# A change to a kernel

A Trainium2 kernel in Tile. Each change is traced through the code before it is run; then its result is given, and at the end why.

## The inputs

From the reference program:

~~~python
D_MODEL = 1024
BATCH = 1
SEQ = 512
DEPTH = 2
DEC_BATCH = 1
DEC_SEQ = 64
PAST_LEN = 512
CHUNK = 64
Q_BLOCK = 128
SB_HEADS = 4
SB_HD = 64
SB_W = SB_HEADS * SB_HD
GLA_HEADS = 4
GLA_DK = 32
GLA_DV = 64
GLA_QK_W = GLA_HEADS * GLA_DK
GLA_W = GLA_HEADS * GLA_DV
GLA_GATE_RANK = 16
GLA_TAU = 16.0
GLA_BLOCK = 16
MLA_HEADS = 8
MLA_Q_LORA = 256
MLA_KV_LORA = 128
MLA_NOPE = 64
MLA_ROPE = 32
MLA_V = 64
MLA_W = MLA_HEADS * MLA_V
ROPE_THETA = 10000.0
MIX_W = SB_W + GLA_W + MLA_W
N_IN = 3 * SB_W + 2 * GLA_QK_W + 2 * GLA_W + GLA_GATE_RANK + MLA_Q_LORA + MLA_KV_LORA + MLA_ROPE
MEM_LEN = 256
MEM_HEADS = 4
MEM_HD = 128
MEM_W = MEM_HEADS * MEM_HD
D_FF = -(-8 * D_MODEL // (3 * 256)) * 256
NORM_EPS = 1e-6
kernel_name = 'hybrid_sb_gla_mla_stream_step'
~~~

The reference program's inputs, by name, type and shape:

~~~text
x_prompt: float32 [1, 512, 1024]
x_sample: float32 [1, 64, 1024]
mem_prompt: float32 [1, 256, 1024]
cache_sb_k: float32 [2, 1, 512, 4, 64]
cache_sb_v: float32 [2, 1, 512, 4, 64]
state_gla: float32 [2, 1, 4, 32, 64]
cache_mla_latent: float32 [2, 1, 512, 128]
cache_mla_krope: float32 [2, 1, 512, 32]
cache_mem_k: float32 [2, 1, 256, 4, 128]
cache_mem_v: float32 [2, 1, 256, 4, 128]
g_mix_norm: float32 [2, 1024]
w_in: float32 [2, 1024, 1968]
w_gla_gate: float32 [2, 16, 128]
b_gla_gate: float32 [2, 128]
g_gla_out: float32 [2, 64]
g_sb_out: float32 [2, 64]
g_cq: float32 [2, 256]
w_uq: float32 [2, 256, 768]
g_qn: float32 [2, 64]
g_qr: float32 [2, 32]
g_kr: float32 [2, 32]
g_ckv: float32 [2, 128]
w_ukv: float32 [2, 128, 1024]
g_kn: float32 [2, 64]
g_mla_out: float32 [2, 64]
w_out: float32 [2, 1024, 1024]
g_cross_norm: float32 [2, 1024]
g_mem_norm: float32 [2, 1024]
w_cq: float32 [2, 1024, 512]
w_ck: float32 [2, 1024, 512]
w_cv: float32 [2, 1024, 512]
g_cqn: float32 [2, 128]
g_ckn: float32 [2, 128]
w_co: float32 [2, 512, 1024]
g_ffn_norm: float32 [2, 1024]
w_gate: float32 [2, 1024, 2816]
w_up: float32 [2, 1024, 2816]
w_down: float32 [2, 2816, 1024]
~~~

## The kernel

This version passes the check below. Parts that the changes do not touch are left out, as marked.

~~~python
from contextlib import ExitStack
import numpy as np
import concourse.bass as bass
import concourse.tile as tile
from concourse import mybir
from concourse.masks import make_identity
from concourse._compat import with_exitstack
F32 = mybir.dt.float32
F32R = mybir.dt.float32r
U32 = mybir.dt.uint32
AF = mybir.ActivationFunctionType
ALU = mybir.AluOpType
AX = mybir.AxisListType
DEPTH = 2
D = 1024
NP = 512
NS = 64
T = NP + NS
PAST = 512
HF = T // 2
KD = D // 128
D_FF = 2816
MEM = 256
EPS = 1e-6
TILES = [(0, 128), (128, 128), (256, 128), (384, 128), (512, 64)]
BIGN = 2304
MLA_SCALE = 96 ** -0.5
MEM_SCALE = 128 ** -0.5
GLA_SCALE = 32 ** -0.5
FFN_GROUPS = [(0, 3), (3, 3), (6, 3), (9, 2)]
@with_exitstack
def tile_hybrid(ctx, tc, ins, outs):
    nc = tc.nc
    I = ins
    (y_p, y_s, o_kp, o_vp, o_sp, o_latp, o_krp, o_mk, o_mv, o_ks, o_vs, o_ss, o_lats, o_krs) = outs
    const = ctx.enter_context(tc.tile_pool(name="const", bufs=1))
    wp = ctx.enter_context(tc.tile_pool(name="wp", bufs=2))
    bp = ctx.enter_context(tc.tile_pool(name="bp", bufs=12))
    up = ctx.enter_context(tc.tile_pool(name="up", bufs=3))
    sp = ctx.enter_context(tc.tile_pool(name="sp", bufs=8))
    pp = ctx.enter_context(tc.tile_pool(name="pp", bufs=1, space=bass.MemoryType.PSUM))
    uid = [0]
    phase = ["in"]
    UB = {"u": 3, "j": 2, "kp": 2, "sg": 2, "R": 1, "oS": 2}
    WB = {"wH": 3, "wL": 3}
    PB = {"D": 3, "S": 2, "T": 2, "O": 1}
    def nm(s):
        uid[0] += 1
        return f"{phase[0]}.{s}_{uid[0]}"
    def big(dt=F32, name="b"):
        return bp.tile([128, BIGN], dt, tag="big", name=nm(name))
    def big4(dt=F32, name="b"):
        return big(dt, name).rearrange("p (a t) -> p a t", t=T)
    def u(tag="u", name=None):
        return up.tile([128, T], F32, tag=tag, name=nm(name or tag), bufs=UB[tag])
    def pt4(name="pt"):
        return up.tile([128, 1024], F32, tag="pt", name=nm(name), bufs=2)
    def small(n, tag="s"):
        return sp.tile([128, 8], F32, tag=tag, name=nm(tag), bufs=8 if tag == "s" else 1)[:, :n]
    def small4():
        return sp.tile([128, 128], F32, tag="s4", name=nm("s4"), bufs=2)
    def ps_(tag):
        return pp.tile([128, 512], F32, tag=tag, name=nm(tag), bufs=PB[tag])
    def cst(shape, name, dt=F32):
        return const.tile(shape, dt, tag=name, name=name)
    TABLES = {AF.Ln: "natural_log_exp_and_others", AF.Exp: "natural_log_exp_and_others",
              AF.Sigmoid: "sigmoid_and_others", AF.Silu: "silu_and_others"}
    held = {"set": None, "load": None, "users": []}
    def behind(ins, earlier):
        tc.add_manual_dep(ins, earlier.name,
                          mybir.DependencyInfo(mybir.DependencyClass.NoSync, mybir.DependencyReason.DATA),
                          reason="one table set at a time")
    def act(out, in_, func, **kw):
        name = TABLES.get(func)
        if name is not None and name != held["set"]:
            load = nc.scalar.preload_act_table_set(name).ins
            for i in held["users"]:
                behind(load, i)
            held.update(set=name, load=load, users=[load])
        ins = nc.scalar.activation(out, in_, func, **kw).ins
        if name is not None:
            behind(ins, held["load"])
            held["users"].append(ins)
    def copyA(out, in_, scale=None):
        if scale is None:
            act(out, in_, AF.Copy)
        else:
            act(out, in_, AF.Identity, scale=scale)
    def tt(out, a, b, op, eng=None):
        (eng or nc.vector).tensor_tensor(out, a, b, op=op)
    def stt(out, a, s, b, op0, op1):
        nc.vector.scalar_tensor_tensor(out, a, s, b, op0=op0, op1=op1)
    MUL, ADD, SUB = ALU.mult, ALU.add, ALU.subtract
    X = const.tile([128, KD, T], F32, tag="X", name="X")
# ... lines 95 to 103 left out
    bd64 = cst([128, 128], "bd64")
# ... lines 105 to 109 left out
    eps1 = cst([128, 1], "eps1")
# ... lines 111 to 125 left out
    rC = cst([128, 5, 16], "rC")
    rS = cst([128, 5, 32], "rS")
    for tab, src in ((rC, I["rope_cos"][:, 0:16]), (rS, I["rope_sin"])):
        nc.sync.dma_start(tab[:, 0:4, :], src[0:512].rearrange("(t p) c -> p t c", p=128))
        nc.sync.dma_start(tab[0:64, 4, :], src[512:576])
    grow = u("u", "grow")[0:84, 0:128]
    nc.vector.memset(grow, 1.0)
    for r0, g in ((0, "g_mix_norm"), (16, "g_cross_norm"), (32, "g_ffn_norm"), (48, "g_mem_norm")):
# ... lines 134 to 137 left out
    for r0, g in ((72, "g_sb_out"), (74, "g_gla_out"), (76, "g_mla_out")):
# ... lines 139 to 141 left out
    nc.sync.dma_start(grow[80:82, 0:64], I["g_kn"])
    gT = cst([128, 84], "gT")
    ps = ps_("T")
    nc.tensor.transpose(ps[:, 0:84], grow, ident[0:84, 0:84])
    nc.vector.tensor_copy(gT, ps[:, 0:84])
    nc.vector.tensor_tensor(gT[:, 78:80], gT[:, 78:80], gT[:, 80:82], op=ALU.mult)
    def layer_gains(l):
        g = up.tile([128, 192], F32, tag="gb", name=nm("gb"), bufs=1)
        c = 0
        for name, n in (("g_ckv", 128), ("g_kr", 32), ("g_qr", 32)):
            nc.sync.dma_start(g[:, c:c + n], I[name][l:l + 1, :].broadcast_to([128, n]))
            c += n
        return g
    def rstd_small(ss, inv_n):
        nc.vector.tensor_scalar(ss, ss, inv_n, EPS, op0=MUL, op1=ADD)
        rows, n = ss.shape[0], ss.shape[1]
        nc.gpsimd.tensor_tensor(ss, ss, mhalf[0:rows, 0:n], op=ALU.pow)
    def rstd_act(ss, inv_n):
        act(ss, ss, AF.Ln, scale=inv_n, bias=eps1[0:ss.shape[0]])
        act(ss, ss, AF.Exp, scale=-0.5)
    def load_w(src, kt, n, src2=None, by="m"):
        n1 = n
        if src2 is not None:
            n += src2.shape[1]
        raw = wp.tile([128, 2048], F32, tag="wraw", name=nm("wraw"), bufs=2)[:, :kt * n].rearrange("p (k n) -> p k n", n=n)
        nc.sync.dma_start(raw[:, :, 0:n1], src.rearrange("(k p) n -> p k n", p=128))
        if src2 is not None:
            nc.sync.dma_start(raw[:, :, n1:n], src2.rearrange("(k p) n -> p k n", p=128))
        parts = []
        if by == "m":
            pc = min(n, 1024 // kt // 128 * 128)
            cuts = [(slice(0, kt), slice(c, min(c + pc, n))) for c in range(0, n, pc)]
        else:
            pk = min(kt, 1024 // n)
            cuts = [(slice(k, min(k + pk, kt)), slice(0, n)) for k in range(0, kt, pk)]
        for ks, cs in cuts:
            nk, ncol = ks.stop - ks.start, cs.stop - cs.start
            H, L = (wp.tile([128, 1024], F32R, tag=tag, name=nm(tag), bufs=WB[tag])[:, 0:nk * ncol].rearrange(
                "p (k n) -> p k n", n=ncol) for tag in ("wH", "wL"))
            copyA(H, raw[:, ks, cs])
            tt(L, raw[:, ks, cs], H, SUB)
            parts.append((H, L))
        if by == "m":
            return [lambda k, c0, c1, i=i: parts[c0 // pc][i][:, k, c0 % pc:c0 % pc + c1 - c0] for i in range(2)]
        return [lambda k, c0, c1, i=i: parts[k // pk][i][:, k % pk, c0:c1] for i in range(2)]
    def mm(out, l, r, first=True, last=True):
        nc.tensor.matmul(out, lhsT=l, rhs=r, start=first, stop=last)
    def mm3(out, lH, lL, rH, rL, first, last):
        mm(out, lH, rH, first, False)
        mm(out, lH, rL, False, False)
        mm(out, lL, rH, False, last)
    def tr(out, in_):
        n = in_.shape[0]
        nc.tensor.transpose(out, in_, ident[0:n, 0:n])
    def ws(w, m0, kt, aH, aL, evac):
        wH, wL = w
        for a in range(2):
            cs = slice(a * HF, (a + 1) * HF)
            d = ps_("D")[:, 0:HF]
            for k in range(kt):
                mm3(d, wH(k, m0, m0 + 128), wL(k, m0, m0 + 128), aH(k)[:, cs], aL(k)[:, cs], k == 0, k == kt - 1)
            evac(a, cs, d)
    def split_to(src, H, L):
        copyA(H, src)
        tt(L, src, H, SUB)
    def rstd_bcast(acc, ones, r, scale=1.0):
        for a in range(2):
            cs = slice(a * HF, (a + 1) * HF)
            d = ps_("T")[:, 0:HF]
            mm(d, ones, acc[:, cs])
            act(r[:, cs], d, AF.Ln, scale=scale, bias=eps1)
        act(r, r, AF.Exp, scale=-0.5)
    class XNorm:
        def __init__(self, g0):
            self.g0 = g0
            self.H = [big4(F32R, "hH"), big4(F32R, "hH")]
            self.L = [big4(F32R, "hL"), big4(F32R, "hL")]
            self.acc = None
        def add(self, k):
            g = gT[:, self.g0 + k:self.g0 + k + 1]
            copyA(self.h(k), X[:, k, :], scale=g)
            stt(self.l(k), X[:, k, :], g, self.h(k), MUL, SUB)
            s = u()
            act(s, X[:, k, :], AF.Square)
            if k == 0:
                self.acc = s
            else:
                tt(s, s, self.acc, ADD, nc.gpsimd)
                self.acc = s
            if k == KD - 1:
                self.R = u("R")
                rstd_bcast(self.acc, ones_x, self.R)
        def h(self, k):
            return self.H[k // 4][:, k % 4, :]
        def l(self, k):
            return self.L[k // 4][:, k % 4, :]
    def o_norm(o, ones, gcol, dest=None, extra=None, scale=1.0):
        s = u()
        act(s, o, AF.Square)
        r = u()
        rstd_bcast(s, ones, r, scale)
        if dest is None:
            dest = r
        stt(dest, o, gT[:, gcol:gcol + 1], r, MUL, MUL)
        if extra is not None:
            tt(dest, dest, extra, MUL)
        return dest
    def x_add(k):
        def evac(a, cs, d):
            tt(X[:, k, cs], X[:, k, cs], d, ADD)
        return evac
# ... lines 253 to 262 left out
    def memory_kv(l, out):
        phase[0] = f"mem{l}"
        H = big(F32R, "mH")[:, 0:KD * MEM].rearrange("p (k c) -> p k c", c=MEM)
        L = big(F32R, "mL")[:, 0:KD * MEM].rearrange("p (k c) -> p k c", c=MEM)
# ... lines 267 to 285 left out
        kv = big(name="mkv")
# ... lines 287 to 323 left out
    def layer(l, xn):
        wi = I["w_in"][l]
        gbl = layer_gains(l)
        phase[0] = f"win{l}"
        Rn = small(5, "Rn")
        pt = ps_("T")
        for t, (r0, rn) in enumerate(TILES):
# ... lines 331 to 354 left out
            def ev(a, cs, d):
                tt(qp[0:64, 2 * p, cs], d[0:64], xn.R[0:64, cs], MUL)
                tt(qp[64:128, 2 * p + 1, cs], d[64:128], xn.R[64:128, cs], MUL)
            ws(w, p * 128, KD, xn.h, xn.l, ev)
        def ka1(t, r0, rn, ps):
            kn = u("j")[0:rn, 0:256]
            copyA(kn, ps, scale=Rn[0:rn, t:t + 1])
            dst = o_kp[l, 0, r0:r0 + rn] if t < 4 else o_ks[l, 0]
            nc.sync.dma_start(dst.rearrange("p h d -> p (h d)"), kn)
            return kn
        def ka2(t, r0, rn, kn):
            pt = ps_("T")
            for p in range(2):
                tr(pt[:, p * 128:p * 128 + rn], kn[:, p * 128:(p + 1) * 128])
            nc.vector.tensor_copy(sbk[:, :, r0:r0 + rn], pt[:, 0:256].rearrange("p (a c) -> p a c", c=128)[:, :, 0:rn])
        nat(256, 256, ka1, ka2)
        def va1(t, r0, rn, ps):
            copyA(sbv[0:rn, t, :], ps, scale=Rn[0:rn, t:t + 1])
            dst = o_vp[l, 0, r0:r0 + rn] if t < 4 else o_vs[l, 0]
            nc.sync.dma_start(dst.rearrange("p h d -> p (h d)"), sbv[0:rn, t, :])
# ... lines 375 to 384 left out
        st = {}
        def rest():
            phase[0] = f"win{l}"
            G = st["G"] = big4(name="G")
# ... lines 389 to 395 left out
            def vg1(t, r0, rn, ps):
                copyA(vg[0:rn, t, :], ps, scale=Rn[0:rn, t:t + 1])
# ... lines 398 to 402 left out
            krn = st["krn"] = up.tile([128, 288], F32, tag="krn", name=nm("krn"), bufs=1).rearrange("p (t c) -> p t c", c=32)
            def lat_T(src, rn, c0):
                pt = ps_("D")
                tr(pt[:, 0:rn], src)
                copyA(lat[:, 0, c0:c0 + rn], pt[:, 0:rn])
                tt(lat[:, 1, c0:c0 + rn], pt[:, 0:rn], lat[:, 0, c0:c0 + rn], SUB)
# ... lines 409 to 435 left out
                def ev(a, cs, d):
                    tt(G[:, 2 + p, cs], d, xn.R[:, cs], MUL)
                    s = u()[:, 0:HF]
                    act(s, G[:, 2 + p, cs], AF.Sigmoid)
                    tt(G[:, 2 + p, cs], G[:, 2 + p, cs], s, MUL, nc.gpsimd)
# ... lines 441 to 466 left out
        oSB = []
        def sb():
            for p in range(2):
                oS = u("oS")
                oSB.append(oS)
                for i in range(4):
                    phase[0] = f"sb{l}"
                    n = 128 * (i + 1)
                    PT = pt4("PT").rearrange("p (h c) -> p h c", h=2)
                    for hh in range(2):
                        h = 2 * p + hh
                        ps = ps_("S")[:, 0:n]
                        mm(ps, qp[:, h, i * 128:(i + 1) * 128], sbk[:, p, 0:n])
                        kp = u("kp")[:, 0:n]
                        sg = u("sg")[:, 0:n]
                        act(kp, ps, AF.Sigmoid, scale=-0.125)
                        act(sg, ps, AF.Sigmoid, scale=0.125)
                        for tl, fill in ((kp, 1.0), (sg, 0.0)):
                            nc.gpsimd.affine_select(tl[:, n - 128:n], tl[:, n - 128:n], pattern=[[-1, 128]],
                                                    compare_op=ALU.is_gt, fill=fill, base=0, channel_multiplier=1)
                        nc.vector.tensor_tensor_scan(kp[:, ::-1], kp[:, ::-1], zero1.broadcast_to([128, n]), 1.0,
                                                     op0=MUL, op1=ADD)
                        tt(sg[:, 0:n - 1], sg[:, 0:n - 1], kp[:, 1:n], MUL)
                        pt = ps_("T")[:, 0:n]
                        for j in range(i + 1):
                            tr(pt[:, j * 128:(j + 1) * 128], sg[:, j * 128:(j + 1) * 128])
                        if hh:
                            copyA(PT[:, hh, 0:n], pt)
                        else:
                            nc.vector.tensor_copy(PT[:, hh, 0:n], pt)
                    po = ps_("O")[:, 0:128]
                    for j in range(i + 1):
                        for hh in range(2):
                            h = 2 * p + hh
                            mm(po[hh * 64:hh * 64 + 64, :], sbv[:, j, h * 64:h * 64 + 64],
                               PT[:, hh, j * 128:(j + 1) * 128], j == 0, j == i)
                    copyA(oS[:, i * 128:(i + 1) * 128], po)
                    yield
                phase[0] = f"sb{l}"
                psp = ps_("S")
                psn = ps_("S")[:, 0:64]
                for hh in range(2):
                    q = qp[:, 2 * p + hh, 512:576]
                    mm(psp[hh * 64:hh * 64 + 64, :], q, sbk[:, p, T:T + 512])
                    mm(psn[hh * 64:hh * 64 + 64, :], q, sbk[:, p, 512:576])
                kp = u("kp")
                sg = u("sg")
                for tl, sc in ((kp, -0.125), (sg, 0.125)):
                    act(tl[:, 0:512], psp, AF.Sigmoid, scale=sc)
                    act(tl[:, 512:576], psn, AF.Sigmoid, scale=sc)
                for tl, fill in ((kp, 1.0), (sg, 0.0)):
                    for hh in range(2):
                        nc.gpsimd.affine_select(tl[hh * 64:hh * 64 + 64, 512:576], tl[hh * 64:hh * 64 + 64, 512:576],
                                                pattern=[[-1, 64]], compare_op=ALU.is_gt, fill=fill, base=0,
                                                channel_multiplier=1)
                nc.vector.tensor_tensor_scan(kp[:, ::-1], kp[:, ::-1], zero1.broadcast_to([128, T]), 1.0, op0=MUL, op1=ADD)
                tt(sg[:, 0:T - 1], sg[:, 0:T - 1], kp[:, 1:T], MUL)
                sample_pv(sg, lambda j, h: sbv[:, 5 + j, h * 64:h * 64 + 64],
                          lambda h: sbv[0:64, 4, h * 64:h * 64 + 64], p, oS)
                yield
        def sample_pv(pr, vpast, vnew, p, oS, r0=0):
            PT = pt4("PT")
            pt = ps_("T")
            for j in range(4):
                tr(pt[:, j * 128:(j + 1) * 128], pr[:, j * 128:(j + 1) * 128])
            nc.vector.tensor_copy(PT[:, 0:512], pt)
            pt = ps_("T")
            tr(pt[0:64, 0:128], pr[:, 512:576])
            copyA(PT[r0:r0 + 64, 512:640], pt[0:64, 0:128])
            po = ps_("O")[:, 0:64]
            for j in range(5):
                for hh in range(2):
                    h = 2 * p + hh
                    c = j * 128 + hh * 64
                    if j < 4:
                        mm(po[hh * 64:hh * 64 + 64, :], vpast(j, h), PT[:, c:c + 64], j == 0, False)
                    else:
                        mm(po[hh * 64:hh * 64 + 64, :], vnew(h), PT[r0:r0 + 64, c:c + 64], False, True)
            copyA(oS[:, 512:576], po)
        weave(sb(), 2, rest(), 1)
        mixH, mixL = [big4(F32R, "mixH")], [big4(F32R, "mixL")]
        def mix_put(i, v):
            split_to(v, mixH[i // 4][:, i % 4, :], mixL[i // 4][:, i % 4, :])
        G, vgx, vg, vga, lat, krn, cT = (st[x] for x in ("G", "vgx", "vg", "vga", "lat", "krn", "cT"))
        def gla():
            phase[0] = f"gla{l}"
            wg = small4()[0:16]
            agT = u("j", "agT")[0:16]
            Dp = vgx[:, 1360:1624].rearrange("p (d n) -> p d n", n=33)
            Ds = vgx[:, 1624:1944].rearrange("p (d n) -> p d n", n=5)
            Usf = vgx[:, 1944:2264]
            Us = Usf.rearrange("p (d n) -> p d n", n=5)
            s0 = small4()[:, 0:64]
            la, ed, eb, enb = u("kp", "la"), u("sg", "ed"), u("sg", "eb"), u("j", "enb")
            nc.sync.dma_start(wg, I["w_gla_gate"][l])
            nc.sync.dma_start(s0, I["state_gla"][l, 0].rearrange("h k v -> (h k) v"))
            pt = ps_("T")
            for t, (r0, rn) in enumerate(TILES[:4]):
                tr(pt[0:16, r0:r0 + rn], vga[0:rn, t, :])
            copyA(agT[:, 0:512], pt[0:16, :])
            pt = ps_("T")
            tr(pt[0:16, 0:64], vga[0:64, 4, :])
            copyA(agT[:, 512:576], pt[0:16, 0:64])
            bias = gT[:, 68 + l:69 + l]
            for a in range(2):
                cs = slice(a * HF, (a + 1) * HF)
                d = ps_("T")[:, 0:HF]
                mm(d, wg, agT[:, cs])
                act(la[:, cs], d, AF.Abs, bias=bias)
                nc.vector.tensor_scalar(ed[:, cs], d, bias, 0.0, op0=ADD, op1=ALU.min)
            act(la, la, AF.Exp, scale=-1.0)
            act(la, la, AF.Ln, bias=one1)
            tt(ed, ed, la, SUB)
            b = la
            scanm = u("kp", "scanm")
            nc.gpsimd.memset(scanm, 1.0)
            nc.gpsimd.memset(scanm.rearrange("p (n c) -> p n c", c=16)[:, :, 0:1], 0.0)
            nc.vector.tensor_tensor_scan(b, scanm, ed, 0.0, op0=MUL, op1=ADD)
# ... lines 585 to 603 left out
            U = Uf.rearrange("p (d n) -> p d n", n=33)
# ... lines 605 to 628 left out
            for c in range(8):
                sl = Uf[:, c * 264:(c + 1) * 264]
                nc.vector.tensor_tensor_scan(sl, Dp.rearrange("p d n -> p (d n)"), sl, 0.0, op0=MUL, op1=ADD)
            nc.vector.tensor_tensor_scan(Usf, Ds.rearrange("p d n -> p (d n)"), Usf, 0.0, op0=MUL, op1=ADD)
            sf = small4()
            nc.gpsimd.tensor_copy(sf[:, 0:64], U[:, :, 32])
            nc.gpsimd.tensor_copy(sf[:, 64:128], Us[:, :, 4])
            nc.sync.dma_start(o_sp[l, 0].rearrange("h k v -> (h k) v"), sf[:, 0:64])
            nc.sync.dma_start(o_ss[l, 0].rearrange("h k v -> (h k) v"), sf[:, 64:128])
            oG = [u("oS", "oG"), u("oS", "oG")]
            for t, (r0, rn) in enumerate(TILES):
                phase[0] = f"gla{l}"
                nb = rn // 16
                ps = ps_("S").rearrange("p (h c) -> p h c", c=128)
                mm(ps[0:rn, :, 0:rn], kt[:, r0:r0 + rn], qtx[:, :, r0:r0 + rn])
                at = u()[:, 0:512].rearrange("p (h c) -> p h c", c=128)
                nc.gpsimd.memset(at[0:rn, :, 0:rn], 0.0)
                nc.vector.copy_predicated(at[0:rn, :, 0:rn], trilm[0:rn, 0:rn].unsqueeze(1).broadcast_to([rn, 4, rn]),
                                          ps[0:rn, :, 0:rn])
                po = ps_("O").rearrange("p (h c) -> p h c", c=128)
                for h in range(4):
                    mm(po[0:64, h, 0:rn], vg[0:rn, t, h * 64:h * 64 + 64], at[0:rn, h, 0:rn], h == 0, False)
                for n in range(nb):
                    S = U[:, :, 8 * t + n] if t < 4 else Us[:, :, n]
                    mm(po[0:64, :, 16 * n:16 * n + 16], S, qtx[:, :, r0 + 16 * n:r0 + 16 * n + 16], False, n == nb - 1)
                for p in range(2):
                    copyA(oG[p][0:64, r0:r0 + rn], po[0:64, 2 * p, 0:rn])
                    nc.vector.tensor_copy(oG[p][64:128, r0:r0 + rn], po[0:64, 2 * p + 1, 0:rn])
                yield
            phase[0] = f"gla{l}"
            for p in range(2):
                mix_put(2 + p, o_norm(oG[p], bd64, 74 + l, extra=G[:, 2 + p, :]))
            yield
        qT = [big4(name="qT"), big4(name="qT")]
        def mlaq():
            w = load_w(I["w_uq"][l], 2, 768, by="k")
            late = None
            for t, (r0, rn) in enumerate(TILES):
                for a in range(2):
                    phase[0] = f"mlaq{l}"
                    d = ps_("D")[0:rn, 0:384]
                    for k in range(2):
                        mm3(d, cT[:, k, r0:r0 + rn], cT[:, 2 + k, r0:r0 + rn],
                            w[0](k, a * 384, (a + 1) * 384), w[1](k, a * 384, (a + 1) * 384), k == 0, k == 1)
                    s = small(8)[0:rn]
                    sq = u("j")[0:rn, 0:384]
                    act(sq, d, AF.Square)
                    s3 = sq.rearrange("p (h c) -> p h c", c=96)
                    nc.vector.tensor_reduce(s[:, 0:4], s3[:, :, 0:64], axis=AX.X, op=ADD)
                    nc.vector.tensor_reduce(s[:, 4:8], s3[:, :, 64:96], axis=AX.X, op=ADD)
                    nc.vector.tensor_scalar(s[:, 0:4], s[:, 0:4], 0.5, None, op0=MUL)
                    rstd_act(s, 1.0 / 32)
                    d3 = d.rearrange("p (h c) -> p h c", c=96)
                    q3 = s3
                    qf = q3[:, :, 64:96]
                    tt(qf, d3[:, :, 64:96], s[:, 4:8].unsqueeze(2).broadcast_to([rn, 4, 32]), MUL)
                    tt(qf, qf, gbl[0:rn, 160:192].unsqueeze(1).broadcast_to([rn, 4, 32]), MUL)
                    tt(q3[:, :, 0:64], d3[:, :, 0:64], s[:, 0:4].unsqueeze(2).broadcast_to([rn, 4, 64]), MUL)
                    qs = small4()[0:rn].rearrange("p (h c) -> p h c", c=32)
                    for b in range(2):
                        tt(qs[:, :, b * 16:b * 16 + 16], qf[:, :, (1 - b) * 16:(1 - b) * 16 + 16],
                           rS[0:rn, t, b * 16:b * 16 + 16].unsqueeze(1).broadcast_to([rn, 4, 16]), MUL, nc.gpsimd)
                    for b in range(2):
                        qh = qf[:, :, b * 16:b * 16 + 16]
                        tt(qh, qh, rC[0:rn, t, :].unsqueeze(1).broadcast_to([rn, 4, 16]), MUL)
                    tt(qf, qf, qs, ADD)
                    if late is not None:
                        late()
                    late = lambda r0=r0, rn=rn, a=a, q3=q3: qtr(r0, rn, a, q3)
                    yield
            late()
        def qtr(r0, rn, a, q3):
            pt = ps_("D").rearrange("p (h c) -> p h c", c=128)
            for h in range(4):
                tr(pt[0:96, h, 0:rn], q3[:, h, :])
            copyA(qT[a][0:96, :, r0:r0 + rn], pt[0:96, :, 0:rn], scale=gT[0:96, 78 + l:79 + l])
        wkv = [None]
        def kv_tile(c0, rn, kr, kT, kc, vdst):
            if wkv[0] is None:
                wkv[0] = load_w(I["w_ukv"][l], 1, 1024, by="k")
            w = wkv[0]
            pr = ps_("D")
            tr(pr[0:32, 0:rn], kr)
            for g in range(2):
                dst = kT[g][64:96, :, kc:kc + rn]
                src = pr[0:32, 0:rn].unsqueeze(1).broadcast_to([32, 4, rn])
                if g:
                    nc.vector.tensor_copy(dst, src)
                else:
                    copyA(dst, src)
            ks = []
            for a in range(2):
                d = ps_("D")[0:rn]
                mm3(d, lat[:, 0, c0:c0 + rn], lat[:, 1, c0:c0 + rn],
                    w[0](0, a * 512, (a + 1) * 512), w[1](0, a * 512, (a + 1) * 512), True, True)
                d3 = d.rearrange("p (h c) -> p h c", c=128)
                s = u("j")[0:rn, 0:256].rearrange("p (h c) -> p h c", c=64)
                act(s, d3[:, :, 0:64], AF.Square)
                q = small(4)[0:rn]
                nc.vector.tensor_reduce(q, s, axis=AX.X, op=ADD)
                rstd_act(q, 1.0 / 64)
                tt(s, d3[:, :, 0:64], q.unsqueeze(2).broadcast_to([rn, 4, 64]), MUL)
                vd = vdst[a] if isinstance(vdst, list) else vdst[:, a * 256:(a + 1) * 256]
                copyA(vd.rearrange("p (h c) -> p h c", c=64), d3[:, :, 64:128])
                ks.append(s.rearrange("p h c -> p (h c)"))
            def late():
                for a in range(2):
                    pt = ps_("D").rearrange("p (h c) -> p h c", c=128)
                    for p in range(2):
                        tr(pt[:, p, 0:rn], ks[a][:, p * 128:(p + 1) * 128])
                    copyA(kT[a][0:64, 0:4:2, kc:kc + rn], pt[0:64, 0:2, 0:rn])
                    nc.vector.tensor_copy(kT[a][0:64, 1:4:2, kc:kc + rn], pt[64:128, 0:2, 0:rn])
            return late
        kTp = [big4(name="kTp"), big4(name="kTp")]
        vp = big4(name="vp")
        def kvp():
            late = None
            for t in range(4):
                phase[0] = f"mlak{l}"
                nl = kv_tile(t * 128, 128, krn[:, t, :], kTp, t * 128, vp[:, t, 0:512])
                if late is not None:
                    late()
                late = nl
                yield
            phase[0] = f"mlak{l}"
            late()
            yield
        def chain2(*gs):
            for g in gs:
                yield from g
        def sb_norms():
            phase[0] = f"sb{l}"
            for p in range(2):
                mix_put(p, o_norm(oSB[p], bd64, 72 + l))
            yield
        weave(chain2(sb_norms(), gla()), 1, chain2(mlaq(), kvp()), 1)
        kTs = [big4(name="kTs"), big4(name="kTs")]
        vsb = big(name="vs")
        vs = vsb[:, 0:2048].rearrange("p (t c) -> p t c", c=512)
        def kvs():
            late = None
            for t in range(5):
                phase[0] = f"mlak{l}"
                if t < 4:
                    nl = kv_tile(T + t * 128, 128, krn[:, 5 + t, :], kTs, t * 128, vs[:, t, 0:512])
                else:
                    nl = kv_tile(512, 64, krn[0:64, 4, :], kTs, 512, [vsb[a * 64:a * 64 + 64, 2048:2304] for a in range(2)])
                if late is not None:
                    late()
                late = nl
                yield
            phase[0] = f"mlak{l}"
            late()
            yield
        def softmax(ps, pr, scale, mask=None):
            s = small(3)
            nc.vector.reduce_max(s[:, 0:1], ps, axis=AX.X)
            nc.vector.tensor_scalar(s[:, 1:2], s[:, 0:1], -scale, None, op0=MUL)
            act(pr, ps, AF.Exp, bias=s[:, 1:2], scale=scale, accum_out=s[:, 2:3])
            nc.vector.reciprocal(s[:, 0:1], s[:, 2:3])
            nc.vector.tensor_scalar(pr, pr, s[:, 0:1], None, op0=MUL)
        oM = big4(name="oM")
        def mlap():
            for p in range(4):
                oS = oM[:, p, :]
                for i in range(4):
                    phase[0] = f"mlap{l}"
                    n = 128 * (i + 1)
                    PT = pt4("PT").rearrange("p (h c) -> p h c", h=2)
                    for hh in range(2):
                        h = 2 * p + hh
                        ps = ps_("S")[:, 0:n]
                        mm(ps, qT[h // 4][0:96, h % 4, i * 128:(i + 1) * 128], kTp[h // 4][0:96, h % 4, 0:n])
                        nc.vector.memset(ps[0:64, n - 64:n], -1e30)
                        pr = u("sg", "pr")[:, 0:n]
                        softmax(ps, pr, MLA_SCALE)
                        pt = ps_("T")[:, 0:n]
                        for j in range(i + 1):
                            tr(pt[:, j * 128:(j + 1) * 128], pr[:, j * 128:(j + 1) * 128])
                        if hh:
                            nc.vector.tensor_copy(PT[:, hh, 0:n], pt)
                        else:
                            copyA(PT[:, hh, 0:n], pt)
                    po = ps_("O")[:, 0:128]
                    for j in range(i + 1):
                        for hh in range(2):
                            h = 2 * p + hh
                            mm(po[hh * 64:hh * 64 + 64, :], vp[:, j, h * 64:h * 64 + 64],
                               PT[:, hh, j * 128:(j + 1) * 128], j == 0, j == i)
                    copyA(oS[:, i * 128:(i + 1) * 128], po)
                    yield
        weave(mlap(), 2, kvs(), 1)
        def mlas():
            for p in range(4):
                phase[0] = f"mlas{l}"
                oS = oM[:, p, :]
                psp = ps_("S")
                psn = ps_("S")[:, 0:64]
                for hh in range(2):
                    h = 2 * p + hh
                    q = qT[h // 4][0:96, h % 4, 512:576]
                    k = kTs[h // 4][0:96, h % 4, :]
                    rows = slice(hh * 64, hh * 64 + 64)
                    mm(psp[rows, :], q, k[:, 0:512])
                    mm(psn[rows, :], q, k[:, 512:576])
                s = small(6)
                nc.vector.reduce_max(s[:, 0:1], psp, axis=AX.X)
                nc.vector.reduce_max(s[:, 1:2], psn, axis=AX.X)
                tt(s[:, 0:1], s[:, 0:1], s[:, 1:2], ALU.max)
                nc.vector.tensor_scalar(s[:, 1:2], s[:, 0:1], -MLA_SCALE, None, op0=MUL)
                pr = u("sg", "pr")
                act(pr[:, 0:512], psp, AF.Exp, bias=s[:, 1:2], scale=MLA_SCALE, accum_out=s[:, 2:3])
                act(pr[:, 512:576], psn, AF.Exp, bias=s[:, 1:2], scale=MLA_SCALE, accum_out=s[:, 3:4])
                tt(s[:, 2:3], s[:, 2:3], s[:, 3:4], ADD)
                nc.vector.reciprocal(s[:, 0:1], s[:, 2:3])
                nc.vector.tensor_scalar(pr, pr, s[:, 0:1], None, op0=MUL)
                sample_pv(pr, lambda j, h: vs[:, j, h * 64:h * 64 + 64],
                          lambda h: vsb[64 * (h // 4):64 * (h // 4) + 64, 2048 + (h % 4) * 64:2112 + (h % 4) * 64],
                          p, oS, 64 * (p // 2))
                yield
        def mix_end():
            for p, _ in enumerate(mlas()):
                phase[0] = f"mlas{l}"
                if p == 0:
                    mixH.append(big4(F32R, "mixH"))
                    mixL.append(big4(F32R, "mixL"))
                mix_put(4 + p, o_norm(oM[:, p, :], bd64, 76 + l))
                yield
        mem = {}
        weave(memory_kv(l, mem), 2, mix_end(), 1)
        phase[0] = f"wout{l}"
        xc = XNorm(16 + 8 * l)
        for c in range(4):
            w = load_w(I["w_out"][l, :, c * 256:(c + 1) * 256], KD, 256)
            for m in range(2):
                ws(w, m * 128, KD, lambda k: mixH[k // 4][:, k % 4, :], lambda k: mixL[k // 4][:, k % 4, :],
                   x_add(2 * c + m))
                xc.add(2 * c + m)
        phase[0] = f"cross{l}"
        mkT, mv = mem["k"], mem["v"]
        skv = big(name="skv")
        skT = skv[:, 0:1024].rearrange("p (h c) -> p h c", c=MEM)
        sv = skv[:, 1024:2048].rearrange("p (t c) -> p t c", c=512)
        sk = pt4("sk").rearrange("p (t c) -> p t c", c=512)
        nc.sync.dma_start(sk, I["cache_mem_k"][l, 0].rearrange("(t p) h d -> p t (h d)", p=128))
        nc.sync.dma_start(sv, I["cache_mem_v"][l, 0].rearrange("(t p) h d -> p t (h d)", p=128))
        for t in range(2):
            pt = ps_("T")
            for h in range(4):
                tr(pt[:, h * 128:(h + 1) * 128], sk[:, t, h * 128:(h + 1) * 128])
            copyA(skT[:, :, t * 128:(t + 1) * 128], pt.rearrange("p (h c) -> p h c", c=128))
        qc = big4(name="qc")
        oc = {}
        def cq(c):
            w = load_w(I["w_cq"][l, :, c * 256:(c + 1) * 256], KD, 256)
            for m in range(2):
                phase[0] = f"cross{l}"
                o = u("oS")
                ws(w, m * 128, KD, xc.h, xc.l, lambda a, cs, d: tt(o[:, cs], d, xc.R[:, cs], MUL))
                o_norm(o, ones_x, 70 + l, qc[:, 2 * c + m, :], scale=8.0)
                yield
        def ca(hp):
            for t in range(5):
                phase[0] = f"cross{l}"
                ps = ps_("S")
                if t < 4:
                    for hh in range(2):
                        mm(ps[:, hh * 256:(hh + 1) * 256], qc[:, 2 * hp + hh, t * 128:(t + 1) * 128], mkT[:, 2 * hp + hh, :])
                    n, nh = 512, 2
                else:
                    for hh in range(2):
                        mm(ps[hh * 64:hh * 64 + 64, 0:256], qc[:, 2 * hp + hh, 512:576], skT[:, 2 * hp + hh, :])
                    n, nh = 256, 1
                s = small(6)
                p3 = ps[:, 0:n].rearrange("p (h c) -> p h c", c=256)
                nc.vector.tensor_reduce(s[:, 0:nh], p3, axis=AX.X, op=ALU.max)
                nc.vector.tensor_scalar(s[:, 2:2 + nh], s[:, 0:nh], -MEM_SCALE, None, op0=MUL)
                pr = u("sg", "pr")[:, 0:n]
                for hh in range(nh):
                    act(pr[:, hh * 256:(hh + 1) * 256], ps[:, hh * 256:(hh + 1) * 256], AF.Exp,
                                         bias=s[:, 2 + hh:3 + hh], scale=MEM_SCALE, accum_out=s[:, 4 + hh:5 + hh])
                nc.vector.reciprocal(s[:, 0:nh], s[:, 4:4 + nh])
                pr3 = pr.rearrange("p (h c) -> p h c", c=256)
                tt(pr3, pr3, s[:, 0:nh].unsqueeze(2).broadcast_to([128, nh, 256]), MUL)
                pt = ps_("T")[:, 0:n]
                for j in range(n // 128):
                    tr(pt[:, j * 128:(j + 1) * 128], pr[:, j * 128:(j + 1) * 128])
                PT = pt4("PT")[:, 0:n]
                copyA(PT, pt)
                if not oc:
                    oc["H"] = big4(F32R, "ocH")
                    oc["L"] = big4(F32R, "ocL")
                po = ps_("O")
                if t < 4:
                    for hh in range(2):
                        for j in range(2):
                            mm(po[:, hh * 128:(hh + 1) * 128], mv[:, j, (2 * hp + hh) * 128:(2 * hp + hh + 1) * 128],
                               PT[:, (2 * hh + j) * 128:(2 * hh + j + 1) * 128], j == 0, j == 1)
                    po3 = po[:, 0:256].rearrange("p (h c) -> p h c", c=128)
                else:
                    for hh in range(2):
                        for j in range(2):
                            mm(po[:, hh * 64:(hh + 1) * 64], sv[:, j, (2 * hp + hh) * 128:(2 * hp + hh + 1) * 128],
                               PT[:, j * 128 + hh * 64:j * 128 + hh * 64 + 64], j == 0, j == 1)
                    po3 = po[:, 0:128].rearrange("p (h c) -> p h c", c=64)
                cs = slice(TILES[t][0], TILES[t][0] + TILES[t][1])
                split_to(po3, oc["H"][:, 2 * hp:2 * hp + 2, cs], oc["L"][:, 2 * hp:2 * hp + 2, cs])
                yield
        run(cq(0))
        weave(ca(0), 2, cq(1), 1)
        run(ca(1))
        xf = XNorm(32 + 8 * l)
        for c in range(2):
            w = load_w(I["w_co"][l, :, c * 512:(c + 1) * 512], 4, 512)
            for m in range(4):
                ws(w, m * 128, 4, lambda k: oc["H"][:, k, :], lambda k: oc["L"][:, k, :], x_add(4 * c + m))
                xf.add(4 * c + m)
        phase[0] = f"ffn{l}"
        nxt = None
        for gi, (c0, ncnk) in enumerate(FFN_GROUPS):
            phase[0] = f"ffn{l}"
            sl = [big4(F32R, "act") for _ in range(3 if ncnk > 2 else 2)]
            aH = lambda k: sl[0][:, k, :] if k < 4 else sl[2][:, k - 4, :]
            aL = lambda k: sl[1][:, k, :] if k < 4 else sl[2][:, k - 2, :]
            for c in range(ncnk):
                cc = (c0 + c) * 256
                w_g = load_w(I["w_gate"][l, :, cc:cc + 256], KD, 256)
                w_u = load_w(I["w_up"][l, :, cc:cc + 256], KD, 256)
                for m in range(2):
                    s = u("kp", "gate")
                    v = u("oS", "up")
                    def eg(a, cs, d):
                        tt(s[:, cs], d, xf.R[:, cs], MUL)
                        act(s[:, cs], s[:, cs], AF.Silu)
                    ws(w_g, m * 128, KD, xf.h, xf.l, eg)
                    ws(w_u, m * 128, KD, xf.h, xf.l, lambda a, cs, d: tt(v[:, cs], d, xf.R[:, cs], MUL))
                    tt(s, s, v, MUL, nc.gpsimd)
                    split_to(s, aH(2 * c + m), aL(2 * c + m))
            kt = 2 * ncnk
            last = gi == len(FFN_GROUPS) - 1
            if last and l + 1 < DEPTH:
                nxt = XNorm(8 * (l + 1))
            for c in range(4):
                w = load_w(I["w_down"][l, c0 * 256:c0 * 256 + kt * 128, c * 256:(c + 1) * 256], kt, 256)
                for m in range(2):
                    ws(w, m * 128, kt, aH, aL, x_add(2 * c + m))
                    if nxt is not None:
                        nxt.add(2 * c + m)
        return nxt
    def run(g):
        for _ in g:
            pass
    def weave(a, na, b, nb):
        live = [[a, na], [b, nb]]
        while live:
            for x in list(live):
                for _ in range(x[1]):
                    try:
                        next(x[0])
                    except StopIteration:
                        live.remove(x)
                        break
    xn = XNorm(0)
    for k in range(KD):
        xn.add(k)
    for l in range(DEPTH):
        xn = layer(l, xn)
    phase[0] = "out"
    for t, (c0, n) in enumerate(TILES):
        y = pt4("y")
        for i in range(0, KD, 4):
            d = ps_("T")
            for j in range(4):
                tr(d[0:n, j * 128:(j + 1) * 128], X[:, i + j, c0:c0 + n])
            if i:
                nc.vector.tensor_copy(y[0:n, i * 128:(i + 4) * 128], d[0:n])
# ... lines 1005 to 1007 left out
_INS = ['x_prompt', 'x_sample', 'mem_prompt', 'cache_sb_k', 'cache_sb_v', 'state_gla', 'cache_mla_latent',
        'cache_mla_krope', 'cache_mem_k', 'cache_mem_v', 'g_mix_norm', 'w_in', 'w_gla_gate', 'b_gla_gate',
        'g_gla_out', 'g_sb_out', 'g_cq', 'w_uq', 'g_qn', 'g_qr', 'g_kr', 'g_ckv', 'w_ukv', 'g_kn', 'g_mla_out',
        'w_out', 'g_cross_norm', 'g_mem_norm', 'w_cq', 'w_ck', 'w_cv', 'g_cqn', 'g_ckn', 'w_co', 'g_ffn_norm',
        'w_gate', 'w_up', 'w_down']
_OUTS = [(1, 512, 1024), (1, 64, 1024), (2, 1, 512, 4, 64), (2, 1, 512, 4, 64), (2, 1, 4, 32, 64), (2, 1, 512, 128),
         (2, 1, 512, 32), (2, 1, 256, 4, 128), (2, 1, 256, 4, 128), (2, 1, 64, 4, 64), (2, 1, 64, 4, 64),
         (2, 1, 4, 32, 64), (2, 1, 64, 128), (2, 1, 64, 32)]
def _rope_tables():
    half = 16
    freqs = (np.float32(10000.0) ** (-np.arange(half, dtype=np.float32) / np.float32(half))).astype(np.float32)
    ang = (np.arange(T, dtype=np.float32)[:, None] * freqs[None, :]).astype(np.float32).astype(np.float64)
    c, s = np.cos(ang).astype(np.float32), np.sin(ang).astype(np.float32)
    return np.concatenate([c, c], 1), np.concatenate([-s, s], 1)
def kernel(**inputs):
# ... lines 1023 to 1029 left out
    for name, a in host.items():
        arrays[f"in_{name}_dram"] = a
        ins[name] = nc.dram_tensor(f"in_{name}_dram", a.shape, mybir.dt.from_np(a.dtype), kind="ExternalInput").ap()
    for i, shape in enumerate(_OUTS):
        outs.append(nc.dram_tensor(f"out_{i}_dram", shape, F32, kind="ExternalOutput").ap())
# ... lines 1035 to 1039 left out
~~~

## The check

Each version is built for the chip and then run in the instruction-level simulator with its race detector on. The run must end, and the outputs must be finite and agree with the reference within bounds. A version can fail by a data race, a semaphore race, a deadlock, NaN or inf, wrong values, a read of memory that it has not written, or a refusal by the build. The simulator fills memory that was never written with NaN and refuses most reads of bytes that still belong to an earlier tile. Tile gives a tile its slot at its first write; tiles of one tag take their slots in the order in which the code first writes them, while other ready work may be reordered; a deadlock over slots is found when the kernel is built. The race detector takes semaphore waits and drains, with what follows from them, as order. Queue order serves between TensorE's matmuls and transposes, except in the row-tile case below; on another engine it does not order a compute instruction's write after an earlier compute instruction's read, whatever the distance. It also counts as data races, when nothing orders them, two engines on one PSUM bank and 32-partition quadrant, reads included; two matmuls from different row tiles of one tiling mode into one bank and quadrant; and two Pool instructions in which different Q7 cores both read or both write the same 16 partitions, the cores being counted from each operand's start partition. A wait on an engine's compute instruction covers its earlier compute instructions. Most reads of SBUF or PSUM bytes last written under another tensor's name are refused, padding included.

## Change 1, to the kernel above

~~~diff
--- before.py
+++ after.py
@@ -43,6 +43,7 @@
     phase = ["in"]
     UB = {"u": 3, "j": 2, "kp": 2, "sg": 2, "R": 1, "oS": 2}
     WB = {"wH": 3, "wL": 3}
+    RB, RC, RD, RE = (2, 3), (1, 1), (2, 1), (1, 2)
     PB = {"D": 3, "S": 2, "T": 2, "O": 1}
     def nm(s):
         uid[0] += 1
@@ -156,9 +157,6 @@
         nc.vector.tensor_scalar(ss, ss, inv_n, EPS, op0=MUL, op1=ADD)
         rows, n = ss.shape[0], ss.shape[1]
         nc.gpsimd.tensor_tensor(ss, ss, mhalf[0:rows, 0:n], op=ALU.pow)
-    def rstd_act(ss, inv_n):
-        act(ss, ss, AF.Ln, scale=inv_n, bias=eps1[0:ss.shape[0]])
-        act(ss, ss, AF.Exp, scale=-0.5)
     def load_w(src, kt, n, src2=None, by="m"):
         n1 = n
         if src2 is not None:
@@ -543,11 +541,53 @@
                     else:
                         mm(po[hh * 64:hh * 64 + 64, :], vnew(h), PT[r0:r0 + 64, c:c + 64], False, True)
             copyA(oS[:, 512:576], po)
-        weave(sb(), 2, rest(), 1)
-        mixH, mixL = [big4(F32R, "mixH")], [big4(F32R, "mixL")]
-        def mix_put(i, v):
-            split_to(v, mixH[i // 4][:, i % 4, :], mixL[i // 4][:, i % 4, :])
-        G, vgx, vg, vga, lat, krn, cT = (st[x] for x in ("G", "vgx", "vg", "vga", "lat", "krn", "cT"))
+        qT = [big4(name="qT"), big4(name="qT")]
+        def mlaq():
+            w = load_w(I["w_uq"][l], 2, 768, by="k")
+            late = None
+            cT = st["cT"]
+            for a in range(2):
+                for t, (r0, rn) in enumerate(TILES):
+                    phase[0] = f"mlaq{l}"
+                    d = ps_("D")[0:rn, 0:384]
+                    for k in range(2):
+                        mm3(d, cT[:, k, r0:r0 + rn], cT[:, 2 + k, r0:r0 + rn],
+                            w[0](k, a * 384, (a + 1) * 384), w[1](k, a * 384, (a + 1) * 384), k == 0, k == 1)
+                    s = small(8)[0:rn]
+                    sq = u("j")[0:rn, 0:384]
+                    act(sq, d, AF.Square)
+                    s3 = sq.rearrange("p (h c) -> p h c", c=96)
+                    nc.vector.tensor_reduce(s[:, 0:4], s3[:, :, 0:64], axis=AX.X, op=ADD)
+                    nc.vector.tensor_reduce(s[:, 4:8], s3[:, :, 64:96], axis=AX.X, op=ADD)
+                    nc.vector.tensor_scalar(s[:, 0:4], s[:, 0:4], 0.5, None, op0=MUL)
+                    rstd_small(s, 1.0 / 32)
+                    d3 = d.rearrange("p (h c) -> p h c", c=96)
+                    q3 = s3
+                    qf = q3[:, :, 64:96]
+                    tt(qf, d3[:, :, 64:96], s[:, 4:8].unsqueeze(2).broadcast_to([rn, 4, 32]), MUL)
+                    tt(qf, qf, gbl[0:rn, 160:192].unsqueeze(1).broadcast_to([rn, 4, 32]), MUL)
+                    tt(q3[:, :, 0:64], d3[:, :, 0:64], s[:, 0:4].unsqueeze(2).broadcast_to([rn, 4, 64]), MUL)
+                    qs = small4()[0:rn].rearrange("p (h c) -> p h c", c=32)
+                    for b in range(2):
+                        tt(qs[:, :, b * 16:b * 16 + 16], qf[:, :, (1 - b) * 16:(1 - b) * 16 + 16],
+                           rS[0:rn, t, b * 16:b * 16 + 16].unsqueeze(1).broadcast_to([rn, 4, 16]), MUL, nc.gpsimd)
+                    for b in range(2):
+                        qh = qf[:, :, b * 16:b * 16 + 16]
+                        tt(qh, qh, rC[0:rn, t, :].unsqueeze(1).broadcast_to([rn, 4, 16]), MUL)
+                    tt(qf, qf, qs, ADD)
+                    if late is not None:
+                        late()
+                    late = lambda r0=r0, rn=rn, a=a, q3=q3: qtr(r0, rn, a, q3)
+                    yield
+            late()
+        def qtr(r0, rn, a, q3):
+            pt = ps_("D").rearrange("p (h c) -> p h c", c=128)
+            for h in range(4):
+                tr(pt[0:96, h, 0:rn], q3[:, h, :])
+            copyA(qT[a][0:96, :, r0:r0 + rn], pt[0:96, :, 0:rn], scale=gT[0:96, 78 + l:79 + l])
+        weave(sb(), *RB, chain2(rest(), mlaq()))
+        mix = big4(name="mix")
+        G, vgx, vg, vga, lat, krn = (st[x] for x in ("G", "vgx", "vg", "vga", "lat", "krn"))
         def gla():
             phase[0] = f"gla{l}"
             wg = small4()[0:16]
@@ -657,51 +697,8 @@
                 yield
             phase[0] = f"gla{l}"
             for p in range(2):
-                mix_put(2 + p, o_norm(oG[p], bd64, 74 + l, extra=G[:, 2 + p, :]))
+                o_norm(oG[p], bd64, 74 + l, mix[:, 2 + p, :], G[:, 2 + p, :])
             yield
-        qT = [big4(name="qT"), big4(name="qT")]
-        def mlaq():
-            w = load_w(I["w_uq"][l], 2, 768, by="k")
-            late = None
-            for t, (r0, rn) in enumerate(TILES):
-                for a in range(2):
-                    phase[0] = f"mlaq{l}"
-                    d = ps_("D")[0:rn, 0:384]
-                    for k in range(2):
-                        mm3(d, cT[:, k, r0:r0 + rn], cT[:, 2 + k, r0:r0 + rn],
-                            w[0](k, a * 384, (a + 1) * 384), w[1](k, a * 384, (a + 1) * 384), k == 0, k == 1)
-                    s = small(8)[0:rn]
-                    sq = u("j")[0:rn, 0:384]
-                    act(sq, d, AF.Square)
-                    s3 = sq.rearrange("p (h c) -> p h c", c=96)
-                    nc.vector.tensor_reduce(s[:, 0:4], s3[:, :, 0:64], axis=AX.X, op=ADD)
-                    nc.vector.tensor_reduce(s[:, 4:8], s3[:, :, 64:96], axis=AX.X, op=ADD)
-                    nc.vector.tensor_scalar(s[:, 0:4], s[:, 0:4], 0.5, None, op0=MUL)
-                    rstd_act(s, 1.0 / 32)
-                    d3 = d.rearrange("p (h c) -> p h c", c=96)
-                    q3 = s3
-                    qf = q3[:, :, 64:96]
-                    tt(qf, d3[:, :, 64:96], s[:, 4:8].unsqueeze(2).broadcast_to([rn, 4, 32]), MUL)
-                    tt(qf, qf, gbl[0:rn, 160:192].unsqueeze(1).broadcast_to([rn, 4, 32]), MUL)
-                    tt(q3[:, :, 0:64], d3[:, :, 0:64], s[:, 0:4].unsqueeze(2).broadcast_to([rn, 4, 64]), MUL)
-                    qs = small4()[0:rn].rearrange("p (h c) -> p h c", c=32)
-                    for b in range(2):
-                        tt(qs[:, :, b * 16:b * 16 + 16], qf[:, :, (1 - b) * 16:(1 - b) * 16 + 16],
-                           rS[0:rn, t, b * 16:b * 16 + 16].unsqueeze(1).broadcast_to([rn, 4, 16]), MUL, nc.gpsimd)
-                    for b in range(2):
-                        qh = qf[:, :, b * 16:b * 16 + 16]
-                        tt(qh, qh, rC[0:rn, t, :].unsqueeze(1).broadcast_to([rn, 4, 16]), MUL)
-                    tt(qf, qf, qs, ADD)
-                    if late is not None:
-                        late()
-                    late = lambda r0=r0, rn=rn, a=a, q3=q3: qtr(r0, rn, a, q3)
-                    yield
-            late()
-        def qtr(r0, rn, a, q3):
-            pt = ps_("D").rearrange("p (h c) -> p h c", c=128)
-            for h in range(4):
-                tr(pt[0:96, h, 0:rn], q3[:, h, :])
-            copyA(qT[a][0:96, :, r0:r0 + rn], pt[0:96, :, 0:rn], scale=gT[0:96, 78 + l:79 + l])
         wkv = [None]
         def kv_tile(c0, rn, kr, kT, kc, vdst):
             if wkv[0] is None:
@@ -726,7 +723,7 @@
                 act(s, d3[:, :, 0:64], AF.Square)
                 q = small(4)[0:rn]
                 nc.vector.tensor_reduce(q, s, axis=AX.X, op=ADD)
-                rstd_act(q, 1.0 / 64)
+                rstd_small(q, 1.0 / 64)
                 tt(s, d3[:, :, 0:64], q.unsqueeze(2).broadcast_to([rn, 4, 64]), MUL)
                 vd = vdst[a] if isinstance(vdst, list) else vdst[:, a * 256:(a + 1) * 256]
                 copyA(vd.rearrange("p (h c) -> p h c", c=64), d3[:, :, 64:128])
@@ -753,15 +750,13 @@
             phase[0] = f"mlak{l}"
             late()
             yield
-        def chain2(*gs):
-            for g in gs:
-                yield from g
         def sb_norms():
             phase[0] = f"sb{l}"
             for p in range(2):
-                mix_put(p, o_norm(oSB[p], bd64, 72 + l))
+                o_norm(oSB[p], bd64, 72 + l, mix[:, p, :])
             yield
-        weave(chain2(sb_norms(), gla()), 1, chain2(mlaq(), kvp()), 1)
+        mem = {}
+        weave(chain2(sb_norms(), gla()), *RC, memory_kv(l, mem))
         kTs = [big4(name="kTs"), big4(name="kTs")]
         vsb = big(name="vs")
         vs = vsb[:, 0:2048].rearrange("p (t c) -> p t c", c=512)
@@ -789,9 +784,9 @@
             nc.vector.tensor_scalar(pr, pr, s[:, 0:1], None, op0=MUL)
         oM = big4(name="oM")
         def mlap():
-            for p in range(4):
-                oS = oM[:, p, :]
-                for i in range(4):
+            for i in range(4):
+                for p in range(4):
+                    oS = oM[:, p, :]
                     phase[0] = f"mlap{l}"
                     n = 128 * (i + 1)
                     PT = pt4("PT").rearrange("p (h c) -> p h c", h=2)
@@ -817,7 +812,10 @@
                                PT[:, hh, j * 128:(j + 1) * 128], j == 0, j == i)
                     copyA(oS[:, i * 128:(i + 1) * 128], po)
                     yield
-        weave(mlap(), 2, kvs(), 1)
+        kv = chain2(kvp(), kvs())
+        next(kv)
+        next(kv)
+        weave(mlap(), *RD, kv)
         def mlas():
             for p in range(4):
                 phase[0] = f"mlas{l}"
@@ -846,24 +844,31 @@
                           lambda h: vsb[64 * (h // 4):64 * (h // 4) + 64, 2048 + (h % 4) * 64:2112 + (h % 4) * 64],
                           p, oS, 64 * (p // 2))
                 yield
+        mixH, mixL = [], []
+        def mix_put(i, v):
+            if i % 4 == 0:
+                mixH.append(big4(F32R, "mixH"))
+                mixL.append(big4(F32R, "mixL"))
+            split_to(v, mixH[i // 4][:, i % 4, :], mixL[i // 4][:, i % 4, :])
         def mix_end():
             for p, _ in enumerate(mlas()):
                 phase[0] = f"mlas{l}"
-                if p == 0:
-                    mixH.append(big4(F32R, "mixH"))
-                    mixL.append(big4(F32R, "mixL"))
                 mix_put(4 + p, o_norm(oM[:, p, :], bd64, 76 + l))
                 yield
-        mem = {}
-        weave(memory_kv(l, mem), 2, mix_end(), 1)
+        def wout(half, done):
+            for c in range(2):
+                w = load_w(I["w_out"][l, half * 512:(half + 1) * 512, c * 512:(c + 1) * 512], 4, 512)
+                for m in range(4):
+                    phase[0] = f"wout{l}"
+                    ws(w, m * 128, 4, lambda k: mixH[half][:, k, :], lambda k: mixL[half][:, k, :], x_add(4 * c + m))
+                    done(4 * c + m)
+                    yield
+        for i in range(4):
+            mix_put(i, mix[:, i, :])
+        weave(mix_end(), *RE, wout(0, lambda k: None))
         phase[0] = f"wout{l}"
         xc = XNorm(16 + 8 * l)
-        for c in range(4):
-            w = load_w(I["w_out"][l, :, c * 256:(c + 1) * 256], KD, 256)
-            for m in range(2):
-                ws(w, m * 128, KD, lambda k: mixH[k // 4][:, k % 4, :], lambda k: mixL[k // 4][:, k % 4, :],
-                   x_add(2 * c + m))
-                xc.add(2 * c + m)
+        run(wout(1, xc.add))
         phase[0] = f"cross{l}"
         mkT, mv = mem["k"], mem["v"]
         skv = big(name="skv")
@@ -935,7 +940,7 @@
                 split_to(po3, oc["H"][:, 2 * hp:2 * hp + 2, cs], oc["L"][:, 2 * hp:2 * hp + 2, cs])
                 yield
         run(cq(0))
-        weave(ca(0), 2, cq(1), 1)
+        weave(ca(0), 2, 1, cq(1))
         run(ca(1))
         xf = XNorm(32 + 8 * l)
         for c in range(2):
@@ -978,7 +983,10 @@
     def run(g):
         for _ in g:
             pass
-    def weave(a, na, b, nb):
+    def chain2(*gs):
+        for g in gs:
+            yield from g
+    def weave(a, na, nb, b):
         live = [[a, na], [b, nb]]
         while live:
             for x in list(live):
~~~

### Trace

1. The diff in order.
 - It adds the tuples `RB, RC, RD, RE`.
 - It removes `rstd_act`. `mlaq` and `kv_tile` now call `rstd_small` (VectorE, then Pool `pow` against `mhalf`), on [rn,8] and [rn,4] slices of tag `s`.
 - `qT` (2 `big`) and `mlaq` move up, `a` becomes the outer loop, and `chain2(rest(), mlaq())` is woven with `sb()`.
 - A new `mix` (1 `big`, fp32) holds normalised SB and GLA outputs instead of an early `mixH[0]`/`mixL[0]`.
 - `memory_kv` is woven with `sb_norms` and `gla`.
 - `mlap` has `i` outermost; `kvp` and `kvs` are chained, stepped twice, then woven with `mlap`.
 - `mixH`/`mixL` are made in `mix_put`; `wout` is split into two K halves.
 - `weave` takes `(a, na, nb, b)`; `chain2` moves outward.

2. Names and argument order. `weave(sb(), *RB, chain2(...))` expands to a, 2, 3, b. The RC, RD and RE calls and `weave(ca(0), 2, 1, cq(1))` match as well. `chain2` is bound before `layer` runs. `cT = st["cT"]` sits in a generator body that starts only after `rest()` is exhausted, so the key can exist; the same entry was read after `rest` before. The unpacking drops `cT`, which no later printed line reads.

3. `rstd_small` arithmetic. It computes (ss·inv_n + EPS)^-0.5; the removed form computed exp(-0.5·ln(inv_n·ss + eps)). With `1/32` after the first four columns are halved, the 64-wide means are right. All operands are in SBUF, so Pool's lack of a PSUM port is not met. Starts are at partition 0 in `ss` and `mhalf`, so each Q7 core keeps its own 16 partitions. `mhalf[0:rows, 0:n]` needs 8 columns; its definition is left out, so its width is not judged. No Ln or Exp remains in `mlaq`, so the table chain does not pit it against the Sigmoids in `sb`.

4. `big` slots in the first weave, 12 available. Printed or named holders are `xn` 4, query, key and value buffers, G, the GLA buffer, `lat` and `cT`: about 11. Do the two `qT` tiles deadlock? Their first write is the `copyA` in `qtr`, after `rest` in code. The printed reads of `xn.h`/`xn.l` lie in `rest` or before it, so four slots come free without needing `qT`. The question closes on that order. With `a` outer, `qT[0]` receives columns 0 to 575 over five tiles, then `qT[1]`; the last `late()` fills columns 512:576 of `qT[1]`. Every read column 0:96 by 576 is written.

5. `mlaq` rotation. Tag `j` has two slots. At trip t, `sq` takes one while `late` of t-1 still reads the other; the next trip takes the latter after `late()`. `sb` uses `kp`, `sg`, `oS`, not `j`. `load_w(..., 2, 768, by="k")` has pk = 1, so two parts occupy two of three `wH` slots; `sb` loads no weights. `D` has three slots and `sb` uses S, T, O. No cycle is seen.

6. Second weave. `mix` is written by `sb_norms` (columns 0, 1) and `gla` (2, 3), each over full T, before `mix_put(i, mix[:, i, :])`. `o_norm` with `dest` given allocates `r` separately; `stt(dest, o, gain, r)` then multiplies by G, equal to the former result. Holders are `qT` 2, G, `vgx`, `lat`, `mix`, the GLA scan buffer and `qtx` (both plausible), and `mH`, `mL`, `mkv`: about 11. Parts of `gla` and `memory_kv` are left out, so tags they share across yields cannot be traced; `oG` stays in both `oS` slots across the yields.

7. Are `kTp` columns ready for the reordered `mlap`? The first `next(kv)` runs tile 0 with no `late`; the second runs tile 1 and `late` of 0. Trips of `mlap` 1 and 2 are i=0, p=0,1 and need tile 0 only. The kv step runs tile 2 and `late` 1. Trips 3 and 4 finish i=0; kv runs tile 3 and `late` 2. Trips 5 to 8 are i=1, needing tile 1, present. Between trips 6 and 7 kv runs `late` 3. i=2 starts at trip 9 and i=3 at trip 13. `vp[:, j]` is written in the tile step itself. All writes precede their reads in code, so Tile traces the dependencies.

8. `kv_tile` rotation. `late` of t holds two `j` tiles while tile t+1 asks for two more, with two slots. Is that a cycle? In `D`, tile t+1 takes `pr`, d0, d1; the late `pt` then needs `pr`'s slot, free after the two copies out of it. Its transposes release the first `j` slot, the new Square on d0 writes, d0 drains, and the second `pt` follows. The manual table edges do not cut it: Square and Copy have no table and Ln/Exp are gone here. `mlap` uses neither D nor j. It closes.

9. `big` during the third weave: `qT` 2, `lat`, `mix`, `mkv`, `kTp` 2, `vp`, `oM`, `kTs` 2, `vsb` = 12. This meets the limit exactly. `kTp`/`vp` come free when `mlap` ends, and `mlap` does not read `kTs`. If the unseen memory code keeps no more, no cycle follows.

10. `mixH` and `wout`. The four `mix_put` calls append `mixH[0]`, `mixL[0]`; `mix_put(4, ...)` appends index 1. `wout(0)` reads index 0 and `wout(1)` runs after `mix_end`. Holders: `qT` 2, `kTs` 2, `vsb`, `oM`, `mkv`, first mix pair 2, second pair 2 = 11 after `mix` drains. The `xc` H/L tiles come later, with `qT`, `kTs`, `vsb` and `oM` done.

11. `wout` indices. Each half is 512 rows, kt = 4, n = 512: raw is 4·512 = 2048, exact. pc = 256, two parts of 1024; m·128 = 0..384 maps to parts 0, 0, 1, 1. K rows 0:512 pair with mix 0..3, 512:1024 with 4..7. X is added twice per column; `xc.add(k)` follows only the second add, and `xc.R` is formed at k = 7. Sums are reordered in fp32 only. As the Trainium skill's PSUM page states, `first_mm` opens each group; `ws` sets it at k = 0 and ends its group before evacuation, so the halves do not share an open group.

12. Weighing. No certain fault emerges. The riskiest new access is the early `mlap` read of `kTp`, closed by the two `next(kv)` calls and `late()`. Remaining doubt lies in unseen tag use of `memory_kv` beside `gla` and in `mhalf`'s width. The forecast is a pass.

Verdict before the run: it passes the check (chance of passing: 77 in 100).

### Result

The version passed the check.

## Why change 1 passed

A near version read memory that it had not written, or went out of bounds:

~~~text
RuntimeError: Attempt to read data for sbuf tensor mlaq0.kTp_333_2296 (id: 207) accessed memory that's potentially conflicting with
  - gla0.U_362_2381 (line 52, id: 228)
~~~

From that version to this one:

~~~diff
--- before.py
+++ after.py
@@ -44,5 +44,5 @@
     UB = {"u": 3, "j": 2, "kp": 2, "sg": 2, "R": 1, "oS": 2}
     WB = {"wH": 3, "wL": 3}
-    RB, RC, RD, RE = (2, 3), (1, 1), (1, 1), (1, 2)
+    RB, RC, RD, RE = (2, 3), (1, 1), (2, 1), (1, 2)
     PB = {"D": 3, "S": 2, "T": 2, "O": 1}
     def nm(s):
@@ -813,5 +813,8 @@
                     copyA(oS[:, i * 128:(i + 1) * 128], po)
                     yield
-        weave(mlap(), *RD, chain2(kvp(), kvs()))
+        kv = chain2(kvp(), kvs())
+        next(kv)
+        next(kv)
+        weave(mlap(), *RD, kv)
         def mlas():
             for p in range(4):
~~~

The weakest place is the start of `mlap()`. The old kernel finished `kvp()` in `weave(chain2(sb_norms(), gla()), 1, chain2(mlaq(), kvp()), 1)`, before `mlap()`. The change puts `kvp()` beside its reader, and `weave` steps its first argument first. The first trip, i=0, p=0, reads `kTp[h // 4][0:96, h % 4, 0:n]` with n=128.

The two `next(kv)` lines supply those bytes. The first runs tile 0: rows 64:96 of `kTp` and `vp[:, 0, 0:512]`. The second runs tile 1, then `late()` of tile 0, which fills rows 0:64, columns 0:128. One call would leave those rows unwritten. With RD = (2, 1), `late()` of tiles 1, 2 and 3 comes before trips 3, 5 and 7; i = 1, 2 and 3 start at trips 5, 9 and 13. `i` outermost gives that slack.

The near version had neither call and RD = (1, 1), so trip 1 was traced before any `kTp` write. Its message names exactly that: a read of `kTp` on bytes conflicting with `U`, an earlier GLA tile. Rule, from the code: Tile derives dependencies from code order, so a read traced before its write does not wait for it. The stated check refuses such a read. Whether one `next(kv)` fails was not run.

On a chip. No chip run of this version is shown, and a pass in the simulator leaves that open.

The trace in hindsight. The forecast was right. Step 7 decided it: it ran both `next(kv)` calls and placed every `late()` before the trip that needs its columns, which is the hazard in the near version's message. Recounted: four trips per `i`, and `late` 3 between trips 6 and 7. The totals of 11, 12 and 11 `big` tiles in steps 6, 9 and 10, and step 11's 2048 and pc = 256, also recount correctly.

Steps 3, 4, 6 and 9 rested partly on left-out lines: the width of `mhalf`, and the `big` holders and shared tags inside `rest`, `gla` and `memory_kv`. The pass settles these for build and simulator: `mhalf` serves eight columns, and slots form no deadlock.

To carry over. When a producer generator is moved from an earlier phase into a weave with its reader, step both by hand from the first trip, counting writes deferred to a later step such as `late()`, and check that every byte read is written earlier in code order.
